# A change to a kernel

A Trainium2 kernel in Tile for eight cores. Each change is traced through the code before it is run; then its result is given, and at the end why.

## The inputs

From the reference program:

~~~python
D_MODEL = 1024
BATCH = 1
SEQ = 1024
DEPTH = 1
MIX_WIDTH = D_MODEL
RET_WIDTH = MIX_WIDTH // 2
RET_HEADS = 4
RET_HEAD_DIM = RET_WIDTH // RET_HEADS
SB_WIDTH = MIX_WIDTH - RET_WIDTH
SB_HEADS = 8
SB_HEAD_DIM = SB_WIDTH // SB_HEADS
IN_PROJ_WIDTH = 4 * RET_WIDTH + 3 * SB_WIDTH
RET_CHUNK = 128
SB_BLOCK = 128
ROPE_BASE = 10000.0
N_EXPERTS = 32
TOP_K = 4
D_FF = D_MODEL
SWIGLU_LIMIT = 7.0
SWIGLU_ALPHA = 1.702
MOE_BLOCK = 128
EPS = 1e-6
kernel_name = "hymba_retention_stickbreaking_moe"
_drawn_inputs = setup_float32
def setup_float32(seed: int = 0) -> dict:
    key = jax.random.key(0)
    ks = jax.random.split(key, 16)
    f32 = jnp.float32
    nrm = lambda k, shape, scale: jax.random.normal(k, shape, f32) * scale
    return {
        "x": nrm(ks[0], (BATCH, SEQ, D_MODEL), 1.0),
        "attn_norm_g": 1.0 + nrm(ks[1], (DEPTH, D_MODEL), 0.02),
        "w_in": nrm(ks[2], (DEPTH, D_MODEL, IN_PROJ_WIDTH), D_MODEL ** -0.5),
        "ret_norm_g": 1.0 + nrm(ks[3], (DEPTH, RET_HEADS, RET_HEAD_DIM), 0.02),
        "sb_q_norm_g": 1.0 + nrm(ks[4], (DEPTH, SB_HEAD_DIM), 0.02),
        "sb_k_norm_g": 1.0 + nrm(ks[5], (DEPTH, SB_HEAD_DIM), 0.02),
        "w_out": nrm(ks[6], (DEPTH, MIX_WIDTH, D_MODEL), MIX_WIDTH ** -0.5),
        "ffn_norm_g": 1.0 + nrm(ks[7], (DEPTH, D_MODEL), 0.02),
        "w_router": nrm(ks[8], (DEPTH, D_MODEL, N_EXPERTS), D_MODEL ** -0.5),
        "b_router": nrm(ks[9], (DEPTH, N_EXPERTS), 0.01),
        "w_gate_up": nrm(ks[10], (DEPTH, N_EXPERTS, D_MODEL, 2 * D_FF), D_MODEL ** -0.5),
        "b_gate_up": nrm(ks[11], (DEPTH, N_EXPERTS, 2 * D_FF), 0.02),
        "w_down": nrm(ks[12], (DEPTH, N_EXPERTS, D_FF, D_MODEL), D_FF ** -0.5),
        "b_down": nrm(ks[13], (DEPTH, N_EXPERTS, D_MODEL), 0.02),
    }
def setup_float32(seed=0):
    import zlib
    import numpy as np
    out = dict(_drawn_inputs(seed))
    spreads = {}
    factors = {'sb_q_norm_g': 3.553,
     'sb_k_norm_g': 3.606,
     'b_gate_up': 5.857,
     'b_down': 6.631,
     'ret_norm_g': 3.289,
     'b_router': 3.039}
    for name, (base, spread) in spreads.items():
        noise = np.random.default_rng([zlib.crc32(name.encode()), seed]).standard_normal(out[name].shape)
        drawn = base * np.exp(spread * noise) if base else spread * noise
        out[name] = __import__('jax').numpy.asarray(drawn.astype(out[name].dtype))
    for name, factor in factors.items():
        out[name] = (out[name] * factor).astype(out[name].dtype)
    return out
def setup_inputs():
    return {k: jnp.asarray(v).astype(jnp.bfloat16) for k, v in setup_float32(0).items()}
~~~

## The kernel

This version passes the check below. Parts that the changes do not touch are left out, as marked.

~~~python
import numpy as np
import concourse.bass as bass
import concourse.tile as tile
from concourse import mybir
from concourse.libnrt import PhysicalAddress
from concourse.replica_groups import get_dma_mask_from_physical, logical_to_physical_core_id
F32 = mybir.dt.float32
BF = mybir.dt.bfloat16
I32 = mybir.dt.int32
AF = mybir.ActivationFunctionType
OP = mybir.AluOpType
AX = mybir.AxisListType
GROUPS = [list(range(8))]
EPS = 1e-6
CAP = 192
NB = 8
D = 1024
def input_shard_spec():
    ax = ("core_a", "core_b", "hbm")
    return {
        "x": (None, ax, None),
        "w_gate_up": (None, ax, None, None),
        "b_gate_up": (None, ax, None),
        "w_down": (None, ax, None, None),
    }
def _consts():
# ... lines 27 to 44 left out
    ones = np.ones((128, 128))
# ... lines 46 to 53 left out
    iota1 = np.tile(np.arange(1, CAP + 1, dtype=np.float32)[None, :], (128, 1)).astype(bf)
# ... lines 55 to 61 left out
def kernel(tc, ins, outs):
    nc = tc.nc
    out = outs[0]
    C = {k: nc.inline_tensor(v, name="c_" + k) for k, v in _consts().items()}
    TT = nc.vector.tensor_tensor
    TS = nc.vector.tensor_scalar
    STT = nc.vector.scalar_tensor_tensor
    ACT = nc.scalar.activation
    MM = nc.tensor.matmul
    GT = nc.gpsimd.tensor_tensor
    PSUM = bass.MemoryType.PSUM
    PC = ((0, 256), (256, 512), (768, 256))
    partial = [nc.dram_tensor(f"partial{h}", [1024 + CAP, w], BF) for h, (_, w) in enumerate(PC)]
    xn_all = nc.dram_tensor("xn_all", [1024, D], BF)
    ET = mybir.EngineType
    def after(ins, dep):
        tc.add_manual_dep(ins.ins, dep.ins.name, mybir.DependencyInfo(mybir.DependencyClass.Sync, mybir.DependencyReason.DATA),
                          reason="order")
    def a2a(outt, inn, pattern, kind="rearrange"):
        with tc.collective(replica_groups=GROUPS, shared_outs=[outt], sems=1) as cc:
            (rv,) = cc.sems
            inc = cc.remote_dma_broadcast_einops(outt, inn, remote_sem=rv, **{kind: pattern})
            cc.wait_inc(rv, inc, acquire=[outt])
    from contextlib import ExitStack
    es = ExitStack()
    with es:
        es.enter_context(tc.manual_schedule(engines={ET.PE, ET.Activation, ET.DVE, ET.SP}))
        nc.scalar.preload_act_table_set("natural_log_exp_and_others")
        cst = es.enter_context(tc.tile_pool(name="cst", bufs=1))
        wgu_p = es.enter_context(tc.tile_pool(name="wgu", bufs=2))
        wd_p = es.enter_context(tc.tile_pool(name="wd", bufs=1))
# ... lines 93 to 96 left out
        ap_ = att.enter_context(tc.tile_pool(name="att", bufs=1))
        x_own = ap_.tile([128, D], BF, name="x_own")
        ld(x_own[:], ins["x"][0])
        g1 = ap_.tile([128, D], BF, name="g1")
        lda(g1[:], ins["attn_norm_g"][0:1, :].to_broadcast([128, D]))
        cb = cst.tile([128, 8, 128], BF, name="cb")
        lda(cb[:], C["cb"][:, :, :])
        ident, nge, rlt, ones, nones, bd, psw, mneg = (cb[:, i, :] for i in range(8))
        epst = cst.tile([128, 1], F32, name="epst")
# ... lines 106 to 108 left out
        w_sb = ap_.tile([128, NB, 576], BF, name="w_sb")
# ... lines 110 to 116 left out
        gcol = cst.tile([128, 2], BF, name="gcol")
        ldg(gcol[0:64, 0:1], ins["sb_q_norm_g"].rearrange("a d -> d a"), allow_slow_non_contiguous=True)
        ldg(gcol[64:128, 0:1], ins["sb_k_norm_g"].rearrange("a d -> d a"), allow_slow_non_contiguous=True)
        gcf = cst.tile([128, 1], F32, name="gcf")
        nc.gpsimd.tensor_scalar(gcf[0:64], gcol[0:64, 0:1], 0.125, None, OP.mult)
        nc.gpsimd.tensor_copy(gcf[64:128], gcol[64:128, 0:1])
        cs = ap_.tile([128, 2, 1024], F32, name="cs")
        intra = ap_.tile([128, 128], F32, name="intra")
        dec = ap_.tile([128, 4], F32, name="dec")
        gr = ap_.tile([128, 64], BF, name="gr")
        xTs = [ap_.tile([128, 512], BF, name=f"xTs{i}") for i in range(2)]
        xT = [ap_.tile([128, 8, 4, 128], BF, name=f"xT{i}") for i in range(2)]
        qkT = ap_.tile([128, 1024], BF, name="qkT")
        kT = ap_.tile([64, 1024], BF, name="kT")
        wk_ctx = tc.tile_pool(name="wk", bufs=2)
        wk = wk_ctx.__enter__()
        ps_ctx = tc.tile_pool(name="ps", bufs=1, space=PSUM)
        ps = ps_ctx.__enter__()
        def bank():
            return ps.tile([128, 512], F32, name="A", bufs=4)
        spb = ap_.tile([128, 36, 128], BF, name="spb")
        junk = spb[:, 0:8, :].rearrange("p a b -> p (a b)")
        s1 = ap_.tile([128, 1], F32, name="s1")
# ... lines 140 to 143 left out
        for i in range(2):
            s = slice(i * 512, (i + 1) * 512)
            STT(xno[:, s], x_own[:, s], s1[:], g1[:, s], OP.mult, OP.mult)
            tp = ps.tile([128, 4, 128], BF, name="A", bufs=4)
            for k in range(4):
                nc.tensor.transpose(tp[:, k, :], xno[:, i * 512 + k * 128:i * 512 + (k + 1) * 128], ident)
            nc.scalar.copy(xTs[i][:], tp[:].rearrange("p k t -> p (k t)"))
        def warm(n, bank_):
            for _ in range(n):
                MM(bank_, ident, cb[:, 0:4, :].rearrange("p a b -> p (a b)"), start=True, stop=True)
        wb = ps.tile([128, 512], F32, name="po")
# ... lines 155 to 161 left out
        probe = cst.tile([1, 4], BF, name="probe")
        m0 = nc.gpsimd.tensor_copy(probe[:], xT[1][0:1, 7, 3, 0:4])
        zt = cst.tile([128, 512], BF, name="zt")
        nc.gpsimd.memset(zt[:], 0.0)
        def zero(h, dep=None):
            w = PC[h][1]
            d_ = ld(partial[h][0:1152, :].rearrange("(p a) c -> p a c", p=128), zt[:, 0:w].unsqueeze(1).to_broadcast([128, 9, w]))
            if dep is not None:
                after(d_, dep)
            ld(partial[h][1152:1024 + CAP, :], zt[0:CAP - 128, 0:w])
# ... lines 172 to 179 left out
        fm = [bank() for _ in range(4)] + [ps.tile([128, 512], F32, name="B", bufs=3)] + [ps.tile([128, 512], F32, name="po")]
        def inproj(i, j):
            t, h = divmod(j, 2)
            m = None
            for k in range(4):
                m = MM(fm[j][:], w_sb[:, i * 4 + k, t * 128:(t + 1) * 128], xT[i][:, 4 * h:4 * h + 4, k, :],
                       start=i == 0 and k == 0, stop=i == 1 and k == 3)
            return m
        sb_tmp = {}
        pr_holder = {}
        def qk_sq(h):
            q2 = wk.tile([128, 512], BF, name="ls")
            ACT(q2[:], fm[h][:], AF.Square)
            sb_tmp[h] = q2
        def qk_norm(h):
            s = slice(h * 512, (h + 1) * 512)
            pst = ps.tile([128, 512], F32, name="B", bufs=3)
            MM(pst[:], bd, sb_tmp[h][:], start=True, stop=True)
            rsd = wk.tile([128, 512], F32, name="le")
            ACT(rsd[:], pst[:], AF.Ln, bias=epst[:], scale=1.0 / 64)
            ACT(rsd[:], rsd[:], AF.Exp, scale=-0.5)
            STT(qkT[:, s], fm[h][:], gcf[:], rsd[:], OP.mult, OP.mult)
        def k_down(h):
            s = slice(h * 512, (h + 1) * 512)
            pk = ps.tile([64, 512], F32, name="B", bufs=3)
            MM(pk[:], cb[:, 0, 64:128], qkT[:, s], start=True, stop=True)
            nc.scalar.copy(kT[:, s], pk[:])
            ab = wk.tile([128, 2, 512], BF, name="ab", bufs=4)
            for i in range(2):
                TT(ab[:, i, :], fm[2 + h][:], cs[:, i, s], OP.mult)
            pr_holder[(0, h)] = ab
# ... lines 211 to 224 left out
        wgus, wds = [], []
        def load_wgu(e, pool, dep=None, n=8):
            wgu = pool.tile([128, 8, 2048], BF, name="wgu")
            src = ins["w_gate_up"][0][e].rearrange("(k p) c -> p k c", p=128)
            for k in range(n):
                d_ = ld(wgu[:, k, :], src[:, k, :])
                if dep is not None and k == 0:
                    after(d_, dep)
            wgus.append(wgu)
        def more_wgu(e, ks, dep=None):
            src = ins["w_gate_up"][0][e].rearrange("(k p) c -> p k c", p=128)
            for i, k in enumerate(ks):
                d_ = ld(wgus[e][:, k, :], src[:, k, :])
                if dep is not None and i == 0:
                    after(d_, dep)
        def load_wd(e, pool, dep=None):
            wd = pool.tile([128, 8, D], BF, name="wd")
            src = ins["w_down"][0][e].rearrange("(k p) c -> p k c", p=128)
            for k in range(0, 8, 2):
                d_ = ld(wd[:, k:k + 2, :], src[:, k:k + 2, :])
                if dep is not None and k == 0:
                    after(d_, dep)
            wds.append(wd)
        wo = ap_.tile([128, 8, D], BF, name="wo")
        for k in range(0, 8, 2):
            ld(wo[:, k:k + 2, :], ins["w_out"][0].rearrange("(k p) d -> p k d", p=128)[:, k:k + 2, :])
        g2 = ap_.tile([128, D], BF, name="g2")
        ld(g2[:], ins["ffn_norm_g"][0:1, :].to_broadcast([128, D]))
        g2c = ap_.tile([128, 8], BF, name="g2c")
        ld(g2c[:], ins["ffn_norm_g"][0].rearrange("(k p) -> p k", p=128), allow_slow_non_contiguous=True)
        wrt = ap_.tile([128, 8, 32], BF, name="wrt")
        ld(wrt[:], ins["w_router"][0].rearrange("(k p) e -> p k e", p=128))
        brt = ap_.tile([128, 32], BF, name="brt")
        ld(brt[:], ins["b_router"][0:1, :].to_broadcast([128, 32]))
        bdn = ap_.tile([32, D], BF, name="bdn")
        ld(bdn[:], ins["b_down"][0])
        identf = cst.tile([128, 128], F32, name="identf")
        ld(identf[:], C["identf"][:, :])
        iota1 = cst.tile([128, CAP], BF, name="iota1")
        ld(iota1[:], C["iota1"][:, :])
        tokv = cst.tile([128, 8, 3], BF, name="tokv")
        ld(tokv[:], C["tokv"][:, :, :])
        padr = cst.tile([128, 2], F32, name="padr")
        ld(padr[:, 0:1], C["padrow"][0:128])
        ld(padr[0:CAP - 128, 1:2], C["padrow"][128:CAP])
        bgu = cst.tile([128, 4, 8, 2], BF, name="bgu")
        for e in range(4):
            ld(bgu[:, e], ins["b_gate_up"][0][e].rearrange("(f p t) -> p f t", p=128, t=2), allow_slow_non_contiguous=True)
        load_wgu(0, wgu_p)
        load_wd(0, wd_p)
        bguf = cst.tile([128, 4, 8, 2], F32, name="bguf")
        nc.gpsimd.tensor_copy(bguf[:], bgu[:])
        wrf = ap_.tile([128, 8, 32], F32, name="wrf")
        GT(wrf[:], wrt[:], g2c[:].unsqueeze(2).to_broadcast([128, 8, 32]), OP.mult)
        ret_send = ap_.tile([128, 8, 66], BF, name="ret_send")
        ret_recv = ap_.tile([128, 8, 66], BF, name="ret_recv")
        sb_send = ap_.tile([128, 8, 64], BF, name="sb_send")
        sb_recv = ap_.tile([128, 8, 64], BF, name="sb_recv")
        rT = [ap_.tile([128, 1024], BF, name=f"rT{t}") for t in range(2)]
        vv = ap_.tile([128, 8, 128], BF, name="vv")
        rg = ap_.tile([128, 8, 64], F32, name="rg")
        slg = ap_.tile([128, 8, 64], F32, name="slg")
        kd = ap_.tile([128, 8, 128], BF, name="kd")
        sc = ap_.tile([128, 8, 128], BF, name="sc")
        st = ap_.tile([128, 8, 64], F32, name="st")
        stb = ap_.tile([128, 8, 64], BF, name="stb")
        rss = ap_.tile([128, 8], F32, name="rss")
        dfr, late = [], []
        def rot_mul(t, h):
            s = slice(h * 512, (h + 1) * 512)
            ab = wk.tile([128, 2, 512], BF, name="ab", bufs=4)
            for i in range(2):
                TT(ab[:, i, :], fm[2 + 2 * t + h][:], cs[:, i, s], OP.mult)
            pr_holder[(t, h)] = ab
        def rot_mm(t, h):
            s = slice(h * 512, (h + 1) * 512)
            ab = pr_holder[(t, h)]
            pb = ps.tile([128, 512], F32, name="B", bufs=3)
            MM(pb[:], ident, ab[:, 0, :], start=True, stop=False)
            MM(pb[:], psw, ab[:, 1, :], start=False, stop=True)
            dfr.append(lambda: nc.scalar.copy(rT[t][:, s], pb[:]))
        def vg(b2):
            pv = ps.tile([128, 2, 192], F32, name="B", bufs=3)
            for bb in range(2):
                b = b2 * 2 + bb
                for k in range(8):
                    MM(pv[:, bb, :], xT[k // 4][:, b, k % 4, :], w_sb[:, k, 384:576], start=k == 0, stop=k == 7)
            b = b2 * 2
            dfr.append(lambda: (nc.vector.tensor_copy(vv[:, b:b + 2, :], pv[:, :, 0:128]),
                                nc.scalar.copy(rg[:, b:b + 2, :], pv[:, :, 128:192])))
        def gate0():
            nc.gpsimd.tensor_scalar(slg[:], rg[:], -1.0, 40.0, OP.mult, OP.min)
        def gate():
            ACT(slg[:], slg[:], AF.Exp)
            ACT(slg[:], slg[:], AF.Ln, bias=1.0)
            ACT(slg[:], slg[:], AF.Exp, scale=-1.0)
            GT(rg[:], rg[:], gr[:].unsqueeze(1).to_broadcast([128, 8, 64]), OP.mult)
            GT(slg[:], slg[:], rg[:], OP.mult)
        def kdt():
            tp = ps.tile([128, 8, 128], BF, name="B", bufs=3)
            for b in range(8):
                nc.tensor.transpose(tp[:, b, :], rT[1][:, b * 128:(b + 1) * 128], ident)
            dfr.append(lambda: ACT(kd[:], tp[:], AF.Copy, scale=dec[:, 1:2]))
        def scores(h):
            pb = ps.tile([128, 4, 128], F32, name="B", bufs=3)
            for i in range(4):
                b = slice((h * 4 + i) * 128, (h * 4 + i + 1) * 128)
                MM(pb[:, i, :], rT[1][:, b], rT[0][:, b], start=True, stop=True)
            dfr.append(lambda: TT(sc[:, h * 4:h * 4 + 4, :], pb[:], intra[:].unsqueeze(1).to_broadcast([128, 4, 128]), OP.mult))
        def kvs():
            pb = ps.tile([128, 8, 64], F32, name="B", bufs=3)
            for b in range(7):
                MM(pb[:, b, :], kd[:, b, :], vv[:, b, 0:64], start=True, stop=True)
            def ev():
                nc.vector.tensor_copy(st[:, 1, :], pb[:, 0, :])
                for b in range(1, 7):
                    STT(st[:, b + 1, :], st[:, b, :], dec[:, 2:3], pb[:, b, :], OP.mult, OP.add)
                nc.gpsimd.tensor_copy(stb[:, 1:8, :], st[:, 1:8, :])
            dfr.append(ev)
        def rout():
            pb = ps.tile([128, 8, 64], F32, name="B", bufs=3)
            for b in range(8):
                MM(pb[:, b, :], sc[:, b, :], vv[:, b, 0:64], start=True, stop=b == 0)
                if b:
                    MM(pb[:, b, :], rT[0][:, b * 128:(b + 1) * 128], stb[:, b, :], start=False, stop=True)
            def ev():
                r2 = cs[:, 1, 0:512].rearrange("p (b f) -> p b f", b=8)
                ACT(r2, pb[:], AF.Square, scale=dec[:, 0:1])
                late.append(lambda: ev2(r2))
            def ev2(r2):
                STT(ret_send[:, :, 0:64], pb[:], dec[:, 0:1], slg[:], OP.mult, OP.mult)
                nc.vector.tensor_reduce(rss[:], r2, AX.X, OP.add)
                nc.gpsimd.tensor_copy(ret_send[:, :, 64], rss[:])
                g_ = GT(ret_send[:, :, 65], rss[:], ret_send[:, :, 64], OP.subtract)
                a2a(ret_recv[:], ret_send[:], "R P S F -> S P R F")
                zero(0, g_)
                zero(2)
# ... lines 362 to 365 left out
        NCH = 9
        zs, les, wws = {}, {}, {}
        def zmm(c):
            z = bank()
            for i in range(4):
                q, k = pairs[c * 4 + i]
                MM(z[:, i * 128:(i + 1) * 128], kT[:, k * 128:(k + 1) * 128], qkT[0:64, q * 128:(q + 1) * 128],
                   start=True, stop=q != k)
                if q == k:
                    MM(z[:, i * 128:(i + 1) * 128], ident, mneg, start=False, stop=True)
            zs[c] = z
        def sb1(c):
            z = zs[c]
            zc = wk.tile([128, 512], F32, name="zc")
            TS(zc[:], z[:], 40.0, None, OP.min)
            le = wk.tile([128, 512], F32, name="le")
            ACT(le[:], zc[:], AF.Exp)
            ACT(le[:], le[:], AF.Ln, bias=1.0)
            les[c] = (le, zc)
        def sb2(c):
            z, (le, zc) = zs[c], les[c]
            TT(spb[:, c * 4:c * 4 + 4, :].rearrange("p a b -> p (a b)"), z[:], le[:], OP.max)
            ls = wk.tile([128, 512], BF, name="ls")
            TT(ls[:], zc[:], le[:], OP.subtract)
            les[c] = ls
        def sb2r(c):
            R = bank()
# ... lines 393 to 408 left out
            def acc(a, b, src):
                MM(R[:, a * 128:b * 128], nones, spb[:, src:src + 1, :].to_broadcast([128, b - a, 128]), start=first[0],
                   stop=False, skip_group_check=True)
                first[0] = False
            for o in old:
                acc(*o)
            MM(R[:], nge, spb[:, c * 4:c * 4 + 4, :], start=first[0], stop=False, skip_group_check=True)
            first[0] = False
            for o in new:
                acc(*o)
            MM(R[:], ident, les[c][:], start=False, stop=True, skip_group_check=True)
            zs[c] = R
            zs[c] = R
        def sb2b(c):
            ww = wk.tile([128, 4, 128], BF, name="ww")
            ACT(ww[:].rearrange("p a b -> p (a b)"), zs[c][:], AF.Exp)
            wws[c] = ww
        def sb3(c):
            for i in range(4):
                q, k = pairs[c * 4 + i]
                if k == q:
                    pr_holder[("po", q)] = True
                MM(pr_holder["po"][:, q, :], wws[c][:, i, :], vv[:, k, 64:128], start=k == q, stop=k == 0)
                if k == 0 and q % 2 == 1:
                    dfr.append(lambda q=q: pr_holder.update(snd=nc.vector.tensor_copy(sb_send[:, q - 1:q + 1, :], pr_holder["po"][:, q - 1:q + 1, :])))
        resid = cst.tile([128, D], F32, name="resid")
        xn = cst.tile([128, D], BF, name="xn")
        Wd = cst.tile([128, 8, 4], F32, name="Wd")
        W4 = cst.tile([128, 8, 4], F32, name="W4")
# ... lines 438 to 443 left out
        def own_norm():
            rsq = ap_.tile([128, 4], F32, name="rsq")
            sv_ = ret_recv[:, :, 64:66].rearrange("p (h t) o -> p h t o", t=2)
            nc.vector.tensor_reduce(rsq[:], sv_, AX.XY, OP.add)
            ACT(rsq[:], rsq[:], AF.Ln, bias=epst[:], scale=1.0 / 128)
            ACT(rsq[:], rsq[:], AF.Exp, scale=-0.5)
            TT(rn.rearrange("p h (t f) -> p h t f", t=2), ret_recv[:, :, 0:64].rearrange("p (h t) f -> p h t f", t=2),
               rsq[:].unsqueeze(2).unsqueeze(3).to_broadcast([128, 4, 2, 64]), OP.mult)
        def own_tr():
            tp = ps.tile([128, 4, 128], BF, name="B", bufs=3)
            for h in range(4):
                nc.tensor.transpose(tp[:, h, :], rn[:, h, :], ident)
            nc.vector.tensor_copy(mixT[:, 0:4, :], tp[:])
        def out2(hs, first, last):
            for n in range(2):
                s = slice(n * 512, (n + 1) * 512)
                for h in hs:
                    MM(p2[n][:], mixT[:, h, :], wo[:, h, s], start=False, stop=last and h == hs[-1])
        zmm(0)
        vg(0)
# ... lines 464 to 471 left out
        for c in range(NCH + 3):
# ... lines 473 to 499 left out
            if c >= 3:
                if c == 3:
                    pr_holder["po"] = ps.tile([128, 8, 64], F32, name="po")
# ... lines 503 to 506 left out
        for n in range(2):
            MM(p2[n][:], ident, x_own[:, n * 512:(n + 1) * 512], start=True, stop=False)
        own_tr()
        out2([0, 1, 2, 3], False, False)
        a2a(sb_recv[:], sb_send[:], "R P S F -> S P R F")
        load_wgu(1, wgu_p, pr_holder["snd"], 6)
        wb = ps.tile([128, 512], F32, name="B", bufs=3)
        warm(8, wb[:])
        tp = ps.tile([128, 4, 128], BF, name="B", bufs=3)
        sbv = sb_recv[:].rearrange("p r f -> p (r f)")
        for h in range(4):
            sbt = nc.tensor.transpose(tp[:, h, :], sbv[:, h * 128:(h + 1) * 128], ident)
        nc.vector.tensor_copy(mixT[:, 4:8, :], tp[:])
        out2([4, 5, 6, 7], False, True)
        x2s = resid
        ss2 = ap_.tile([128, 2], F32, name="ss2")
        b0 = ap_.tile([128, 1], F32, name="b0")
        pT = [ps.tile([128, 4, 128], F32, name="A", bufs=4) for _ in range(2)]
        for n in range(2):
            s = slice(n * 512, (n + 1) * 512)
            nc.scalar.copy(x2s[:, s], p2[n][:])
            ACT(jk, x2s[:, s], AF.Square, accum_out=ss2[:, n:n + 1])
            for k in range(4):
                nc.tensor.transpose(pT[n][:, k, :], x2s[:, (n * 4 + k) * 128:(n * 4 + k + 1) * 128], identf[:])
        TT(xg2[:, 0:512], x2s[:, 0:512], g2[:, 0:512], OP.mult)
        TS(b0[:], ss2[:, 0:1], 1.0 / D, EPS, OP.mult, OP.add)
        nc.vector.tensor_copy(x2T[:, 0:4, :], pT[0][:])
        TT(xg2[:, 512:], x2s[:, 512:], g2[:, 512:], OP.mult)
        nc.scalar.copy(x2T[:, 4:8, :], pT[1][:])
        ssq = ap_.tile([128, 1], F32, name="ssq")
        ACT(ssq[:], ss2[:, 1:2], AF.Ln, bias=b0[:], scale=1.0 / D)
        ACT(ssq[:], ssq[:], AF.Exp, scale=-0.5)
        TS(xn[:, 0:512], xg2[:, 0:512], ssq[:], None, OP.mult)
        ACT(xn[:, 512:], xg2[:, 512:], AF.Copy, scale=ssq[:])
        pl = ps.tile([128, 32], F32, name="B", bufs=3)
        for k in range(8):
            MM(pl[:], x2T[:, k, :], wrf[:, k, :], start=k == 0, stop=k == 7)
        lg = ap_.tile([128, 32], F32, name="lg")
        STT(lg[:], pl[:], ssq[:], brt[:], OP.mult, OP.add)
        t8 = ap_.tile([128, 8], F32, name="t8")
        nc.vector.max(t8[:], lg[:])
        nmx = ap_.tile([128, 1], F32, name="nmx")
        TS(nmx[:], t8[:, 0:1], -1.0, None, OP.mult)
        ee = ap_.tile([128, 32], F32, name="ee")
        ACT(ee[:], lg[:], AF.Exp, bias=nmx[:])
        nc.scalar.preload_act_table(AF.Sigmoid)
        ws = ap_.tile([128, 1], F32, name="ws")
        wdv = Wd[:].rearrange("p a b -> p (a b)")
        STT(wdv, lg[:], t8[:, 3:4], ee[:], OP.is_ge, OP.mult, accum_out=ws[:])
        nc.vector.reciprocal(ws[:], ws[:])
        wdone = TS(wdv, wdv, ws[:], None, OP.mult)
        XC = ((0, 320), (320, 1024))
        xa = [xn_all[:, a:b] for a, b in XC]
        with tc.collective(replica_groups=GROUPS, shared_outs=[W4[:], xn_all[:, :]], sems=3) as cc:
            i1 = cc.remote_dma_broadcast_einops(xa[0], xn[:, 0:320], remote_sem=cc.sems[1], repeat="R p c -> S (R p) c", exact_deps=True)
            i0 = cc.remote_dma_broadcast_einops(W4[:], Wd[:], remote_sem=cc.sems[0], rearrange="R p S a -> S p R a")
# ... lines 563 to 567 left out
        pw = ps.tile([32, 128], F32, name="B", bufs=3)
        nc.tensor.transpose(pw[:], wdv, identf[:])
        WTb = ap_.tile([32, 128], BF, name="WTb")
        nc.scalar.copy(WTb[:], pw[:])
        for n in range(2):
            s = slice(n * 512, (n + 1) * 512)
            MM(p2[n][:], WTb[:], bdn[:, s], start=False, stop=True, skip_group_check=True)
            nc.scalar.copy(resid[:, s], p2[n][:])
        mk = cst.tile([128, 8, 4], BF, name="mk")
        TS(mk[:], W4[:], 0.0, None, OP.is_gt)
        pp = ps.tile([128, 8, 4], F32, name="B", bufs=3)
        MM(pp[:], rlt, mk[:], start=True, stop=False)
        for b in range(7):
            MM(pp[:, b + 1:, :], ones, mk[:, b:b + 1, :].to_broadcast([128, 7 - b, 4]), start=False, stop=b == 6)
        wt = cst.tile([128, 4, 8], F32, name="wt")
        nc.vector.tensor_copy(wt[:], W4[:].rearrange("p b e -> p e b"))
        tw = cst.tile([128, 4, 8, 5], BF, name="tw")
        nc.vector.tensor_copy(tw[:, :, :, 0:3], tokv[:].unsqueeze(1).to_broadcast([128, 4, 8, 3]))
        nc.vector.tensor_copy(tw[:, :, :, 3], wt[:])
        TT(tw[:, :, :, 4], wt[:], tw[:, :, :, 3], OP.subtract)
        pm = cst.tile([128, 8, 4], F32, name="pm")
        STT(pm[:], pp[:], 1.0, mk[:], OP.add, OP.mult)
        ps_ctx.__exit__(None, None, None)
        wk_ctx.__exit__(None, None, None)
        att.close()
        wgu2_p = es.enter_context(tc.tile_pool(name="wgu2", bufs=1))
        wd2_p = es.enter_context(tc.tile_pool(name="wd2", bufs=2))
        with tc.tile_pool(name="mo", bufs=2) as mo, tc.tile_pool(name="mo1", bufs=1) as m1, \
                tc.tile_pool(name="ps3", bufs=1, space=PSUM) as ps:
            pgs = [ps.tile([128, 2, CAP], F32, name=f"pg{i}") for i in range(3)]
            yps = [ps.tile([128, 2, CAP], F32, name=f"yp{i}") for i in range(2)]
            for p in pgs + yps:
                nc.scalar.copy(p[:].rearrange("p a b -> p (a b)"), zt[:, 0:2 * CAP])
            MT = ((0, 128), (128, CAP - 128))
            igs, xgs, full = {}, {}, [False]
            si = m1.tile([128, 4, 2, 5], F32, name="si")
            Ss, gis, igd = {}, {}, {}
            def sbuild(e, bs=range(8)):
                if bs[0] == 0:
                    Ss[e] = mo.tile([128, 8, CAP], BF, name="S", bufs=3)
                S = Ss[e]
                for b in bs:
                    TS(S[:, b, :], iota1[:], pm[:, b, e:e + 1], None, OP.is_equal)
            def idx(e):
                S = Ss[e]
                pi2 = ps.tile([128, 2, 5], F32, name="pi")
                pis_ = [pi2[:, 0, :], pi2[:, 1, :]]
                for t, (o, m) in enumerate(MT):
                    pi = pis_[t]
                    for b in range(8):
                        MM(pi[0:m], S[:, b, o:o + m], tw[:, e, b, :], start=b == 0, stop=b == 7)
                for t, (o, m) in enumerate(MT):
                    ig = m1.tile([128, 1], I32, name=f"ig{e}{t}")
                    with nc.allow_low_precision("integer index"):
                        igd[e] = nc.vector.tensor_reduce(ig[0:m], pis_[t][0:m, 0:2], AX.X, OP.add)
                    igs[2 * e + t] = ig
                for t, (o, m) in enumerate(MT):
                    ig = igs[2 * e + t]
                    nc.scalar.copy(si[0:m, e, t, :], pis_[t][0:m])
                    xg = m1.tile([128, D], BF, name=f"xg{e % 2}{t}")
                    gis[e] = nc.gpsimd.indirect_dma_start(xg[0:m], None, xn_all[:, :], bass.IndirectOffsetOnAxis(ap=ig[0:m, 0:1], axis=0))
                    xgs[2 * e + t] = xg
            sbuild(0)
            sbuild(1, range(4))
            idx(0)
            sbuild(1, range(4, 8))
            def dyn(ap, e):
                return ap if full[0] else ap.shape_from_register(sr[e])
            pcnt = ps.tile([128, 4], F32, name="pi")
            for b in range(8):
                MM(pcnt[:], ones, mk[:, b, :], start=b == 0, stop=b == 7)
            cnt = m1.tile([128, 4], I32, name="cnt")
            TS(cnt[:], pcnt[:], float(CAP), 1.0, OP.min, OP.max)
            mxc = m1.tile([128, 1], F32, name="mxc")
            nc.vector.tensor_reduce(mxc[:], pcnt[:], AX.X, OP.max)
            wb = ps.tile([128, 512], F32, name="pt", bufs=2)
            idx(1)
            warm(6, wb[:])
            sbuild(2)
            sbuild(3)
            more = m1.tile([128, 1], F32, name="more")
            TS(more[:], mxc[:], float(CAP), None, OP.is_gt)
            for r in range(2, -(-1024 // CAP)):
                STT(more[:], mxc[:], float(r * CAP), more[:], OP.is_gt, OP.add)
            morei = m1.tile([128, 1], I32, name="morei")
            nc.vector.tensor_copy(morei[:], more[:])
            wv = m1.tile([128, 4, 2], F32, name="wv")
            fi = m1.tile([128, 4, 2, 2], F32, name="fi")
            isx = m1.tile([128, 4, 2], I32, name="isx")
            def scat_idx(es=slice(0, 4)):
                for t, (o, m) in enumerate(MT):
                    p = slice(0, m)
                    nc.gpsimd.tensor_tensor(wv[p, es, t], si[p, es, t, 3], si[p, es, t, 4], OP.add)
                    nc.gpsimd.tensor_tensor(fi[p, es, t, 0], si[p, es, t, 0], si[p, es, t, 1], OP.add)
                    nc.gpsimd.tensor_scalar(fi[p, es, t, 1], si[p, es, t, 2], -1.0, 1.0, OP.mult, OP.add)
                    nc.gpsimd.tensor_scalar(fi[p, es, t, 1], fi[p, es, t, 1], padr[p, t:t + 1], None, OP.mult)
            def scat_int(es=slice(0, 4)):
                for t, (o, m) in enumerate(MT):
                    nc.vector.tensor_tensor(isx[0:m, es, t], fi[0:m, es, t, 0], fi[0:m, es, t, 1], OP.add)
            nreg = [nc.tensor.value_load(cnt[0:1, e:e + 1], min_val=1, max_val=CAP) for e in range(4)]
            sr = [nc.tensor.shape_register(e) for e in range(4)]
            xgT, hT, ybuf, ys = {}, {}, {}, {}
            npg = [0]
            lastsc = []
            def XT(e):
                xgT[e] = mo.tile([128, 8, CAP], BF, name="xgT")
                for t, (o, m) in enumerate(MT):
                    pt = ps.tile([128, 8, 128], BF, name="pt", bufs=2)
                    for k in range(8):
                        nc.tensor.transpose(pt[:, k, 0:m], xgs[2 * e + t][0:m, k * 128:(k + 1) * 128], ident[0:m, 0:m])
                    if t == 0:
                        nc.vector.tensor_copy(xgT[e][:, :, o:o + m], pt[:, :, 0:m])
                    else:
                        nc.scalar.copy(xgT[e][:, :, o:o + m], pt[:, :, 0:m])
                if not full[0]:
                    nc.tensor.move_shape([sr[e]], [[(1, nreg[e])]])
                hT[e] = mo.tile([128, 8, CAP], BF, name="hT")
            def GU(e, f2, fine=False):
                ga = mo.tile([128, 2, CAP], BF, name="ga", bufs=3)
                up = mo.tile([128, 2, CAP], BF, name="up", bufs=2)
                sg = mo.tile([128, 2, CAP], BF, name="sg", bufs=2)
                for i in range(2):
                    f = f2 * 2 + i
                    pg = pgs[npg[0] % 3]
                    npg[0] += 1
                    wv_ = wgus[e][:, :, f * 256:(f + 1) * 256].rearrange("p k (c t) -> p k c t", t=2)
                    for t in range(2):
                        for k in range(8):
                            MM(dyn(pg[:, t, :], e), wv_[:, k, :, t], dyn(xgT[e][:, k, :], e),
                               start=k == 0, stop=k == 7)
                    TS(ga[:, i, :], pg[:, 0, :], bguf[:, e, f, 0:1], 7.0, OP.add, OP.min)
                    ACT(up[:, i, :], pg[:, 1, :], AF.Identity, bias=bguf[:, e, f, 1:2])
                    if fine or i == 1:
                        j = slice(i, i + 1) if fine else slice(0, 2)
                        ACT(sg[:, j], ga[:, j], AF.Sigmoid, scale=1.702)
                        TS(up[:, j], up[:, j], -7.0, 7.0, OP.max, OP.min)
                        STT(ga[:, j], up[:, j], 1.0, ga[:, j], OP.add, OP.mult)
                        TT(hT[e][:, 2 * f2 + j.start:2 * f2 + j.stop, :], ga[:, j], sg[:, j], OP.mult)
            def DN(e, h, d2s=(0, 1), split=8):
                if d2s[0] == 0:
                    ybuf[(e, h)] = mo.tile([128, 4, CAP], BF, name="yTs", bufs=3)
                yTs = ybuf[(e, h)]
                for fs in (range(split), range(split, 8)):
                    for d2 in d2s:
                        yp = yps[d2]
                        for i in range(2):
                            c0 = h * 512 + (d2 * 2 + i) * 128
                            for f in fs:
                                MM(dyn(yp[:, i, :], e), wds[e][:, f, c0:c0 + 128], dyn(hT[e][:, f, :], e),
                                   start=f == 0 and (split == 8 or i == 0), stop=f == 7, skip_group_check=split < 8)
                        if 7 in fs:
                            nc.scalar.copy(yTs[:, 2 * d2:2 * d2 + 2, :], yp[:])
            def YT(e, d0, nd, ps_):
                if d0 == 0:
                    ys[e] = mo.tile([128, 2, D], BF, name="y")
                y = ys[e]
                pt = ps.tile([128, 2, 4, 128], BF, name="pt", bufs=2)
                for t, (o, m) in enumerate(MT):
                    for d in range(nd):
                        h, dd = divmod(d0 + d, 4)
                        nc.tensor.transpose(pt[0:m, t, d, :], ybuf[(e, h)][:, dd, o:o + m], ident)
                cs_ = slice(d0 * 128, (d0 + nd) * 128)
                TS(y[:, 0, cs_], pt[:, 0, 0:nd].rearrange("p a b -> p (a b)"), wv[:, e, 0:1], None, OP.mult)
                m = MT[1][1]
                ACT(y[0:m, 1, cs_], pt[0:m, 1, 0:nd].rearrange("p a b -> p (a b)"), AF.Copy, scale=wv[0:m, e, 1:2])
                for p in ps_:
                    c0, w = PC[p]
                    sc_ = []
                    for t, (o, m) in enumerate(MT):
                        sc_.append(nc.gpsimd.indirect_dma_start(partial[p][:, :], bass.IndirectOffsetOnAxis(ap=isx[0:m, e, t:t + 1], axis=0),
                                                                y[0:m, t, c0:c0 + w], None, compute_op=OP.add))
                    tc.declare_no_dep(sc_[1].ins, sc_[0].ins, reason="one expert's slots go to distinct rows")
                    for x in sc_[:1]:
                        if lastsc and not full[0]:
                            tc.add_manual_dep(x.ins, lastsc[0].ins.name, mybir.DependencyInfo(mybir.DependencyClass.NoSync, mybir.DependencyReason.SCHED_ONLY),
                                              reason="order of the scatters")
                        if not full[0]:
                            lastsc[:] = [sc_[1]]
            more_wgu(1, [7], igd[1])
            load_wd(1, wd2_p)
            load_wgu(2, wgu2_p)
            load_wd(2, wd2_p)
            load_wgu(3, wgu_p)
            load_wd(3, wd_p)
            XT(0)
            GU(0, 0)
            idx(2)
            GU(0, 1)
            idx(3)
            scat_idx()
            GU(0, 2)
            for e in range(2):
                XT(e + 1)
                GU(e, 3)
                GU(e + 1, 0)
                DN(e, 0)
                if e == 0:
                    scat_int()
                DN(e, 1, (0,))
                YT(e, 0, 4, (0,))
                DN(e, 1, (1,))
                GU(e + 1, 1)
                YT(e, 4, 4, (1, 2))
                GU(e + 1, 2)
            tb = wgu_p.tile([128, 8, 2048], BF, name="wgu")
            sl_ = [tb[:, :, q * 256:q * 256 + 256] for q in range(4)]
            ag_ = [tb[:, :, 1024 + q * 256:1280 + q * 256] for q in range(4)]
            rem_ = [a[:, 1:8, :] for a in ag_]
            GU(2, 3)
            XT(3)
            DN(2, 0, split=6)
            DN(2, 1)
            YT(2, 0, 4, (0,))
            GU(3, 0)
            YT(2, 4, 4, (1, 2))
            GU(3, 1)
            GU(3, 2)
            GU(3, 3, fine=True)
            DN(3, 0, split=7)
            YT(3, 0, 2, (0,))
            DN(3, 1, (0,))
            DN(3, 1, (1,))
            YT(3, 2, 4, (1,))
            YT(3, 6, 2, (2,))
            nmore = nc.values_load(morei[0:1, 0:1], min_val=0, max_val=-(-1024 // CAP) - 1)
            full[0] = True
            with tc.If(nmore > 0):
                with tc.For_i(0, nmore, 1):
                    TS(pm[:], pm[:], float(-CAP), None, OP.add)
                    for e in range(4):
                        sbuild(e)
                        idx(e)
                        scat_idx(slice(e, e + 1))
                        scat_int(slice(e, e + 1))
                        load_wgu(e, wgu2_p)
                        wgus[e] = wgus.pop()
                        load_wd(e, wd2_p)
                        wds[e] = wds.pop()
                        XT(e)
                        for f2 in range(4):
                            GU(e, f2)
                        DN(e, 0)
                        YT(e, 0, 4, (0,))
                        DN(e, 1)
                        YT(e, 4, 4, (1, 2))
            QC = [(q * 256, 256) for q in range(4)]
            qsrc = [partial[0][0:1024, :], partial[1][0:1024, 0:256], partial[1][0:1024, 256:512], partial[2][0:1024, :]]
            wb = ps.tile([128, 512], F32, name="pi")
            warm(12, wb[:])
            ov = out[0].rearrange("(r p) c -> p r c", p=128)
            def to_rank0(cc, ps_, early=False):
                for arm in tc.SwitchCoreId([ET.Pool, ET.SP]):
                    r = arm.logical % 8
                    phys = [logical_to_physical_core_id(arm.logical - r + q, arm.node_id_4) for q in range(8)]
                    mask = get_dma_mask_from_physical(phys[r], phys[0])
                    for p in ps_:
                        o, w = QC[p]
                        sem = cc.sems[4 + p]
                        if r == 0:
                            cc.wait_inc(sem, sum(get_dma_mask_from_physical(phys[q], phys[0]).bit_count() for q in range(1, 8)), acquire=[rem_[p]])
                            ld(ov[:, :, o:o + w], ag_[p])
                        else:
                            pa = PhysicalAddress.from_phys(phys[0], node_id=arm.node_id_4)
                            cc.remote_dma(ag_[p][:, r, :], ag_[p][:, 0, :], remote_sem=sem, pid=pa.pnc,
# ... lines 832 to 835 left out
            with tc.collective(replica_groups=GROUPS, shared_outs=sl_ + rem_, sems=10) as cc:
                def send(p):
                    return cc.remote_dma_broadcast_einops(sl_[p], qsrc[p], remote_sem=cc.sems[p], rearrange="R (S p) c -> S p R c",
                                                           local_sem=cc.sems[9])
                def total(p, inc):
                    o, w = QC[p]
                    cc.wait_inc(cc.sems[p], inc, acquire=[sl_[p]])
                    pf = ps.tile([128, 512], F32, name="pt", bufs=2)
                    for r in range(8):
                        MM(pf[:, 0:w], ident, sl_[p][:, r, :], start=r == 0, stop=r == 7)
                    TT(ag_[p][:, 0, :], pf[:, 0:w], resid[:, o:o + w], OP.add)
                incs = [send(0)]
                tc.add_manual_dep(cc.last_trigger.ins, lastsc[0].ins.name, mybir.DependencyInfo(mybir.DependencyClass.NoSync, mybir.DependencyReason.SCHED_ONLY),
# ... lines 849 to 851 left out
                wb = ps.tile([128, 512], F32, name="pi")
                warm(8, wb[:])
                incs.append(send(2))
                to_rank0(cc, [0], True)
# ... lines 856 to 861 left out
~~~

## The check

Each version is built for the chip and then run in the instruction-level simulator with its race detector on. The run must end, and the outputs must be finite and agree with the reference within bounds. A version can fail by a data race, a semaphore race, a deadlock, NaN or inf, wrong values, a read of memory that it has not written, or a refusal by the build. The simulator fills memory that was never written with NaN and refuses most reads of bytes that still belong to an earlier tile. Tile gives a tile its slot at its first write; tiles of one tag take their slots in the order in which the code first writes them, while other ready work may be reordered; a deadlock over slots is found when the kernel is built.

## Change 1, to the kernel above

~~~diff
--- before.py
+++ after.py
@@ -599,15 +599,18 @@
             for p in pgs + yps:
                 nc.scalar.copy(p[:].rearrange("p a b -> p (a b)"), zt[:, 0:2 * CAP])
             MT = ((0, 128), (128, CAP - 128))
-            igs, xgs, full = {}, {}, [False]
+            igs, xgs, full, fwt = {}, {}, [False], {}
             si = m1.tile([128, 4, 2, 5], F32, name="si")
             Ss, gis, igd = {}, {}, {}
             def sbuild(e, bs=range(8)):
                 if bs[0] == 0:
-                    Ss[e] = mo.tile([128, 8, CAP], BF, name="S", bufs=3)
+                    if full[0]:
+                        Ss[e] = mo.tile([128, 2, D], BF, name="y")[:].rearrange("p a b -> p (a b)")[:, 0:8 * CAP].rearrange("p (b c) -> p b c", b=8)
+                    else:
+                        Ss[e] = mo.tile([128, 8, CAP], BF, name="S", bufs=3)
                 S = Ss[e]
                 for b in bs:
-                    TS(S[:, b, :], iota1[:], pm[:, b, e:e + 1], None, OP.is_equal)
+                    TS(S[:, b, :], iota1[:], (pmf if full[0] else pm)[:, b, e:e + 1], None, OP.is_equal)
             def idx(e):
                 S = Ss[e]
                 pi2 = ps.tile([128, 2, 5], F32, name="pi")
@@ -627,30 +630,6 @@
                     xg = m1.tile([128, D], BF, name=f"xg{e % 2}{t}")
                     gis[e] = nc.gpsimd.indirect_dma_start(xg[0:m], None, xn_all[:, :], bass.IndirectOffsetOnAxis(ap=ig[0:m, 0:1], axis=0))
                     xgs[2 * e + t] = xg
-            sbuild(0)
-            sbuild(1, range(4))
-            idx(0)
-            sbuild(1, range(4, 8))
-            def dyn(ap, e):
-                return ap if full[0] else ap.shape_from_register(sr[e])
-            pcnt = ps.tile([128, 4], F32, name="pi")
-            for b in range(8):
-                MM(pcnt[:], ones, mk[:, b, :], start=b == 0, stop=b == 7)
-            cnt = m1.tile([128, 4], I32, name="cnt")
-            TS(cnt[:], pcnt[:], float(CAP), 1.0, OP.min, OP.max)
-            mxc = m1.tile([128, 1], F32, name="mxc")
-            nc.vector.tensor_reduce(mxc[:], pcnt[:], AX.X, OP.max)
-            wb = ps.tile([128, 512], F32, name="pt", bufs=2)
-            idx(1)
-            warm(6, wb[:])
-            sbuild(2)
-            sbuild(3)
-            more = m1.tile([128, 1], F32, name="more")
-            TS(more[:], mxc[:], float(CAP), None, OP.is_gt)
-            for r in range(2, -(-1024 // CAP)):
-                STT(more[:], mxc[:], float(r * CAP), more[:], OP.is_gt, OP.add)
-            morei = m1.tile([128, 1], I32, name="morei")
-            nc.vector.tensor_copy(morei[:], more[:])
             wv = m1.tile([128, 4, 2], F32, name="wv")
             fi = m1.tile([128, 4, 2, 2], F32, name="fi")
             isx = m1.tile([128, 4, 2], I32, name="isx")
@@ -664,8 +643,6 @@
             def scat_int(es=slice(0, 4)):
                 for t, (o, m) in enumerate(MT):
                     nc.vector.tensor_tensor(isx[0:m, es, t], fi[0:m, es, t, 0], fi[0:m, es, t, 1], OP.add)
-            nreg = [nc.tensor.value_load(cnt[0:1, e:e + 1], min_val=1, max_val=CAP) for e in range(4)]
-            sr = [nc.tensor.shape_register(e) for e in range(4)]
             xgT, hT, ybuf, ys = {}, {}, {}, {}
             npg = [0]
             lastsc = []
@@ -690,7 +667,7 @@
                     f = f2 * 2 + i
                     pg = pgs[npg[0] % 3]
                     npg[0] += 1
-                    wv_ = wgus[e][:, :, f * 256:(f + 1) * 256].rearrange("p k (c t) -> p k c t", t=2)
+                    wv_ = (fwt['gu'] if full[0] else wgus[e])[:, :, f * 256:(f + 1) * 256].rearrange("p k (c t) -> p k c t", t=2)
                     for t in range(2):
                         for k in range(8):
                             MM(dyn(pg[:, t, :], e), wv_[:, k, :, t], dyn(xgT[e][:, k, :], e),
@@ -707,13 +684,14 @@
                 if d2s[0] == 0:
                     ybuf[(e, h)] = mo.tile([128, 4, CAP], BF, name="yTs", bufs=3)
                 yTs = ybuf[(e, h)]
+                wd = fwt["d"] if full[0] else wds[e]
                 for fs in (range(split), range(split, 8)):
                     for d2 in d2s:
                         yp = yps[d2]
                         for i in range(2):
                             c0 = h * 512 + (d2 * 2 + i) * 128
                             for f in fs:
-                                MM(dyn(yp[:, i, :], e), wds[e][:, f, c0:c0 + 128], dyn(hT[e][:, f, :], e),
+                                MM(dyn(yp[:, i, :], e), wd[:, f, c0:c0 + 128], dyn(hT[e][:, f, :], e),
                                    start=f == 0 and (split == 8 or i == 0), stop=f == 7, skip_group_check=split < 8)
                         if 7 in fs:
                             nc.scalar.copy(yTs[:, 2 * d2:2 * d2 + 2, :], yp[:])
@@ -743,6 +721,50 @@
                                               reason="order of the scatters")
                         if not full[0]:
                             lastsc[:] = [sc_[1]]
+            def dyn(ap, e):
+                return ap if full[0] else ap.shape_from_register(sr[e])
+            pcnt = ps.tile([128, 4], F32, name="pi")
+            for b in range(8):
+                MM(pcnt[:], ones, mk[:, b, :], start=b == 0, stop=b == 7)
+            sbuild(0, range(4))
+            mxi = m1.tile([128, 1], I32, name="mxi")
+            nc.vector.tensor_reduce(mxi[:], pcnt[:], AX.X, OP.max)
+            sbuild(0, range(4, 8))
+            cnt = m1.tile([128, 4], I32, name="cnt")
+            TS(cnt[:], pcnt[:], float(CAP), 1.0, OP.min, OP.max)
+            mx = nc.values_load(mxi[0:1, 0:1], min_val=0, max_val=1024)
+            with tc.If(mx > CAP):
+                full[0] = True
+                pmf = m1.tile([128, 8, 4], F32, name="pmf")
+                nc.vector.tensor_copy(pmf[:], pm[:])
+                with tc.For_i(0, (mx + (CAP - 1)) // CAP - 1, 1):
+                    TS(pmf[:], pmf[:], float(-CAP), None, OP.add)
+                    for e in range(4):
+                        sbuild(e)
+                        idx(e)
+                        scat_idx(slice(e, e + 1))
+                        scat_int(slice(e, e + 1))
+                        load_wgu(e, wgu2_p)
+                        fwt["gu"] = wgus.pop()
+                        load_wd(e, wd2_p)
+                        fwt["d"] = wds.pop()
+                        XT(e)
+                        for f2 in range(4):
+                            GU(e, f2)
+                        DN(e, 0)
+                        YT(e, 0, 4, (0,))
+                        DN(e, 1)
+                        YT(e, 4, 4, (1, 2))
+                full[0] = False
+            idx(0)
+            sbuild(1)
+            wb = ps.tile([128, 512], F32, name="pt", bufs=2)
+            idx(1)
+            warm(6, wb[:])
+            sbuild(2)
+            sbuild(3)
+            nreg = [nc.tensor.value_load(cnt[0:1, e:e + 1], min_val=1, max_val=CAP) for e in range(4)]
+            sr = [nc.tensor.shape_register(e) for e in range(4)]
             more_wgu(1, [7], igd[1])
             load_wd(1, wd2_p)
             load_wgu(2, wgu2_p)
@@ -789,27 +811,6 @@
             DN(3, 1, (1,))
             YT(3, 2, 4, (1,))
             YT(3, 6, 2, (2,))
-            nmore = nc.values_load(morei[0:1, 0:1], min_val=0, max_val=-(-1024 // CAP) - 1)
-            full[0] = True
-            with tc.If(nmore > 0):
-                with tc.For_i(0, nmore, 1):
-                    TS(pm[:], pm[:], float(-CAP), None, OP.add)
-                    for e in range(4):
-                        sbuild(e)
-                        idx(e)
-                        scat_idx(slice(e, e + 1))
-                        scat_int(slice(e, e + 1))
-                        load_wgu(e, wgu2_p)
-                        wgus[e] = wgus.pop()
-                        load_wd(e, wd2_p)
-                        wds[e] = wds.pop()
-                        XT(e)
-                        for f2 in range(4):
-                            GU(e, f2)
-                        DN(e, 0)
-                        YT(e, 0, 4, (0,))
-                        DN(e, 1)
-                        YT(e, 4, 4, (1, 2))
             QC = [(q * 256, 256) for q in range(4)]
             qsrc = [partial[0][0:1024, :], partial[1][0:1024, 0:256], partial[1][0:1024, 256:512], partial[2][0:1024, :]]
             wb = ps.tile([128, 512], F32, name="pi")
~~~

### Trace

1. The hunks in order.
   - Hunk 1 adds `fwt`. `sbuild` gains a `full[0]` arm that takes a `mo` tile of tag `y` (bufs=2), viewed as 8 by CAP, instead of tag `S` (bufs=3), and uses `pmf` as its scalar.
   - Hunk 2 removes the early `sbuild`/`idx` calls, `dyn`, `pcnt`, `cnt`, `mxc`, the warm block and `more`/`morei`.
   - Hunk 3 removes `nreg`/`sr` from their old place.
   - Hunks 4 and 5 make `GU` and `DN` take weights from `fwt` when `full[0]` is true.
   - Hunk 6 puts back `dyn`, `pcnt` and `cnt`, adds `mxi`, `mx` and `pmf`, moves the If and loop ahead of the main experts, then issues `idx(0)`, `sbuild(1)`, `idx(1)`, `sbuild(2)`, `sbuild(3)`, `nreg` and `sr`.
   - Hunk 7 deletes the old tail loop.

2. Size and layout of the new S view. The `y` tile is 2 * 1024 = 2048 BF16 elements per partition. The view takes 8 * 192 = 1536 of them and splits them as (8, 192). `S[:, b, :]` is 192 contiguous elements, matching `iota1`. Dim 0 is untouched. Legal.

3. `pmf` and the passes. `pmf` is copied from `pm`, and each trip subtracts 192. Trip 1 matches positions 193 to 384 against `iota1` 1 to 192. For mx=400 the bound is (400+191)//192-1 = 2, so the last trip covers 385 to 576. For mx=1024 it is 1215//192-1 = 5, covering positions up to 1152. An unrouted token has pm=0 and becomes negative, so it never matches. `pm` itself now survives for the main pass. The name is only evaluated when `full[0]` is true, after its assignment. Closed.

4. `mxi` is an I32 max reduction of `pcnt` in PSUM. Counts are at most 1024, exact in fp32. The kernel wraps its add reductions into I32 in `allow_low_precision`; this max is not wrapped. A maximum accumulates no rounding, but whether the builder's check covers it is not shown, nor is the floor division by 192 of a register value. These remain residual H risks.

5. PSUM. `pcnt` is tag `pi`, one slot. Its readers `mxi` and `cnt` are both issued before the If, so the loop's `idx` may take the bank after them. Banks: three `pg`, two `yp`, one `pi`, two `pt`, making 8. Closed.

6. Weights. At the If, `wgus` holds experts 0 and 1 and `wds` holds expert 0. `load_wgu(e, wgu2_p)` appends a third entry and `fwt["gu"] = wgus.pop()` removes that same one; `wds` likewise. After the loop `load_wd(1)` lands at index 1 and `load_wgu(2)` at index 2. The main lists are intact. `wgu2` has one slot; the load for e=1 waits for expert 0's `GU` reads, which do not depend on that load. Closed.

7. Registers and scatter order. In the loop `dyn` returns `ap` without touching `sr`, and `XT` skips `move_shape`, so the later definition of `sr` is safe. `lastsc` is only updated when not full, so the first main scatter meets an empty list. Accumulating scatters touch the same `partial` rows from both passes; the Trainium skill warns that an accumulating DMA loses data beside another one unless its semaphore is awaited. Only the pair of one expert is declared independent, with distinct rows; the tracked dependencies on `partial` hold for the rest.

8. State rebound by the loop: which names does the main pass reuse without rebuilding? `igs`, `xgs`, `gis` and `igd` are rebound by the main `idx(0..3)`. `si` is rewritten for each expert before the main `scat_idx()`. `wv`, `fi` and `isx` are rewritten by `scat_idx()`/`scat_int()`. `xgT`, `hT`, `ybuf` and `ys` are rebound by `XT`, `DN` and `YT`. `npg[0]` advances by 8 per expert, 32 in all, and only rotates `pgs`. That leaves `Ss`.

9. `Ss` in the order the Python executes.
   - `sbuild(0, range(4))` runs with `full[0]` False: `Ss[0] = mo.tile([128, 8, CAP], BF, name="S", bufs=3)`. `sbuild(0, range(4, 8))` fills its second half. This tile holds the main selection for expert 0.
   - Then `full[0] = True`, and tracing the loop body calls `sbuild(e)` with e=0, whose `bs[0] == 0` gives `Ss[e] = mo.tile([128, 2, D], BF, name="y")[:]...`. The binding to the S tile is lost. e=1, 2, 3 rebind likewise.
   - After `full[0] = False` comes `idx(0)` directly. `sbuild(1)`, `sbuild(2)` and `sbuild(3)` restore entries 1 to 3, but no `sbuild(0)` follows.
   - The Python body is traced once whatever the runtime branch does, so the rebinding is certain.

10. What does `idx(0)` read? `S = Ss[e]`, then `MM(pi[0:m], S[:, b, o:o + m], tw[:, e, b, :], ...)`. S is the loop's `y` tile, written only by the eight `TS` inside `with tc.If(mx > CAP)`. With 1024 tokens, 4 choices and 32 experts the mean count is 128, and with a near-symmetric router a count above 192 is unlikely, though the exact counts cannot be formed here. With the branch skipped, those eight writes do not execute. The bytes are in `mo`, opened after `att.close()`, so they are unwritten or hold an earlier tile's data. The stationary operand of the first `idx(0)` matmul then reads memory nobody wrote for that tile. Were the branch taken, it would read an overflow selection and expert 0 would gather the wrong rows.

11. Could the slots deadlock first? The first loop S tile stays live until `idx(0)` after the loop, holding one of two `y` slots. The other serves YT(0)'s `y`, then the S of e=1, free after its `idx`, then YT(1)'s `y`, and so on: every remaining loop tile fits one slot in sequence. The traced loop does not lock by count, though how the build treats a tile escaping a dynamic loop is not shown.

12. Weighing. The certain fault is the lost binding of `Ss[0]`. It is met in `idx(0)`, before any main expert computes, so the likely first report is a read of a tile whose writes were skipped. A build objection, over the tile outliving the loop or the I32 max, is possible earlier but not established; wrong values would need the branch taken. The forecast is a bad read of memory, with a deadlock or refusal at build as the lesser alternatives.

Verdict before the run: it reads memory that it has not written, or goes out of bounds (chance of passing: 4 in 100).

### Result

The version read memory that it had not written, or went out of bounds.

~~~text
concourse.bass_interp.WorkerFailure: Worker process crashed during simulation: 1 (exit code 1), 2 (exit code 1), 3 (exit code 1), 4 (exit code 1), 5 (exit code 1), 6 (exit code 1), 7 (exit code 1), 8 (exit code 1)
Worker 1 raised RuntimeError: Attempt to read data for sbuf tensor y_1024 (id: 127) accessed memory that's potentially conflicting with
- bdn_296 (line 259, id: 38)
(The other workers' errors are in this exception's `raised`, and on stderr.)
~~~

## Trying a fix

Steps 9 and 10 found it: `y_1024` is the `y` slot that the traced loop left in `Ss[0]`, unwritten when the branch is skipped, and its bytes still belong to `bdn_296`. `idx(0)` needs the earlier S tile back; saving the binding avoids a second build of it.

~~~diff
--- before.py
+++ after.py
@@ -734,4 +734,5 @@
             TS(cnt[:], pcnt[:], float(CAP), 1.0, OP.min, OP.max)
             mx = nc.values_load(mxi[0:1, 0:1], min_val=0, max_val=1024)
+            s_main = Ss[0]
             with tc.If(mx > CAP):
                 full[0] = True
@@ -757,4 +758,5 @@
                         YT(e, 4, 4, (1, 2))
                 full[0] = False
+                Ss[0] = s_main
             idx(0)
             sbuild(1)
~~~

Both halves of the saved tile are written before the branch, so `idx(0)` reads written bytes whether or not the loop runs. The tile holds one of three S slots across the loop, which uses none; `sbuild(3)` takes it after `idx(0)`. Left open are the first gather from `xn_all`, now inside the branch with its wait for the collective, and the moved scatters. Neither shows a definite fault, so passing is likelier than not. Chance of passing: 77 in 100.

The patched version passed the check.

The run confirms that `idx(0)`, given back the S tile filled before the If, builds and passes the whole check; the patched version was not run on a chip. The patch cures the fault and gives up no part of the change: the loop stays ahead of the main experts, and one S slot of three stays held until `idx(0)`. Entries 1 to 3 are rebuilt by `sbuild(1)` to `sbuild(3)`, so the printed code shows no other place to mend.

## Why change 1 failed

The rule that decides the case is the checker's refusal to read bytes that still belong to an earlier tile; that the handle was rebound while Python traced the branch is read from the code. Before the change the loop stood after every main reader of `Ss`, so its rebinding harmed none of them. A chip would be harmed too: by the code, the stationary operand would be stale bytes with the branch skipped, or an overflow selection with it taken, so expert 0's gather indices and weights would be wrong (not run).

The trace in hindsight. Step 9 decided it by following `Ss` through the traced branch, and step 10 carried it to the unwritten `y` bytes. The message bears out step 10's alternative of an earlier tile's data. Recounted: the view is 8 * 192 = 1536 of 2048 elements, the loop bound is 2 for mx=400 and 5 for mx=1024, and `npg[0]` rises by 32.

Step 10's skipped branch rested on a likelihood, which the message supports. The failing version's run settles, as far as the build goes, step 4's doubts about the I32 max and the register division, and step 11's about a slot deadlock: the build went through to simulation. The pass of the patched version shows that no second fault that the check can find stood behind the first on these inputs. Where the branch is skipped, as the message suggests, the loop body does not run, so the pass leaves its gathers, scatters and values at the new place untested.

To carry over. When a block that rebinds Python-side tile handles moves ahead of code that still uses them, list every name and dictionary entry it rebinds and check that each later reader gets the tile it is meant to read, written on every path that leads to it.
